# Final RMS norm: gain applied on ScalarE into a reused buffer, last square moved to VectorE, closing multiply done in chunk pairs

A Trainium2 kernel in raw Bass, reviewed for correctness before it was run.

## The reference

~~~python
import jax, jax.numpy as jnp
from jax import lax
import numpy as np
D_MODEL = 1024
BATCH = 1
SEQ = 256
DEPTH = 2
DEC_BATCH = 8
DEC_SEQ = 1
PAST_LEN = 2048
PAGE_SIZE = 128
POOL_WIDTH = D_MODEL // 2
POOL_WINDOWS = (2, 4, 8, 16)
POOL_GROUPS = len(POOL_WINDOWS)
POOL_GROUP_DIM = POOL_WIDTH // POOL_GROUPS
POOL_BUF = max(POOL_WINDOWS) - 1
RET_HEADS = 8
RET_HEAD_DIM = 64
RET_WIDTH = RET_HEADS * RET_HEAD_DIM
RET_CHUNK = 128
ROPE_THETA = 10000.0
MIX_WIDTH = POOL_WIDTH + RET_WIDTH
IN_WIDTH = POOL_WIDTH + 4 * RET_WIDTH
D_FF = 2816
N_EXPERTS = 8
TOP_K = 2
D_FF_EXPERT = 1408
N_DENSE = (DEPTH + 1) // 2
N_MOE = DEPTH // 2
PLE_DIM = 256
NORM_EPS = 1e-6
kernel_name = "hymba_pool_retention_moe_step"
def rmsnorm(x, g):
    xf = x.astype(jnp.float32)
    y = xf * lax.rsqrt(jnp.mean(xf * xf, axis=-1, keepdims=True) + NORM_EPS)
    return (y * g.astype(jnp.float32)).astype(x.dtype)
def rope(x, pos):
    half = RET_HEAD_DIM // 2
    inv = ROPE_THETA ** (-jnp.arange(half, dtype=jnp.float32) / half)
    ang = pos.astype(jnp.float32)[:, None] * inv[None, :]
    cos = jnp.cos(ang)[None, :, None, :]
    sin = jnp.sin(ang)[None, :, None, :]
    xf = x.astype(jnp.float32)
    x1, x2 = xf[..., :half], xf[..., half:]
    return jnp.concatenate([x1 * cos - x2 * sin, x1 * sin + x2 * cos], axis=-1)
def pool_mixer(u, buf, pos0, w_pool, scale):
    B, L, _ = u.shape
    xp = jnp.concatenate([buf.astype(u.dtype), u], axis=1)
    c = jnp.cumsum(xp.astype(jnp.float32), axis=1)
    c = jnp.pad(c, ((0, 0), (1, 0), (0, 0)))
    end = c[:, POOL_BUF + 1:POOL_BUF + 1 + L]
    pos = pos0 + jnp.arange(L)
    means = []
    for g, w in enumerate(POOL_WINDOWS):
        sl = slice(g * POOL_GROUP_DIM, (g + 1) * POOL_GROUP_DIM)
        s = end[:, :, sl] - c[:, POOL_BUF + 1 - w:POOL_BUF + 1 - w + L, sl]
        cnt = jnp.minimum(pos + 1, w).astype(jnp.float32)[None, :, None]
        means.append(s / cnt)
    mean = jnp.concatenate(means, axis=-1)
    d = (mean - u.astype(jnp.float32)).reshape(B, L, POOL_GROUPS, POOL_GROUP_DIM)
    y = jnp.einsum('blgc,gcd->blgd', d, w_pool.astype(jnp.float32)).reshape(B, L, POOL_WIDTH)
    y = y * scale.astype(jnp.float32)
    return y, xp[:, -POOL_BUF:]
def retention(q, k, v, S0):
    B, L, H, D = q.shape
    C = RET_CHUNK if L % RET_CHUNK == 0 else L
    n = L // C
    log_g = jnp.log1p(-jnp.power(2.0, -5.0 - jnp.arange(H, dtype=jnp.float32)))
    idx = jnp.arange(C, dtype=jnp.float32)
    rel = idx[:, None] - idx[None, :]
    dmask = jnp.where(rel >= 0, jnp.exp(log_g[:, None, None] * jnp.maximum(rel, 0.0)), 0.0)
    xi = jnp.exp(log_g[None, :] * (idx[:, None] + 1.0))
    zeta = jnp.exp(log_g[None, :] * (C - 1.0 - idx)[:, None])
    g_c = jnp.exp(log_g * C)
    def to_chunks(t):
        return t.reshape(B, n, C, H, D).swapaxes(0, 1)
    def step(S, qkv):
        qc, kc, vc = qkv
        sc = jnp.einsum('bnhd,bmhd->bhnm', qc, kc) * dmask[None]
        inner = jnp.einsum('bhnm,bmhe->bnhe', sc, vc)
        cross = jnp.einsum('bnhd,bhde->bnhe', qc, S) * xi[None, :, :, None]
        S = S * g_c[None, :, None, None] + jnp.einsum('bmhd,bmhe->bhde', kc * zeta[None, :, :, None], vc)
        return S, inner + cross
    S, o = lax.scan(step, S0.astype(jnp.float32), (to_chunks(q), to_chunks(k), to_chunks(v)))
    return o.swapaxes(0, 1).reshape(B, L, H, D), S
def mixer(hn, buf, S, pos0, w_in, w_pool, pool_scale, w_o):
    B, L, _ = hn.shape
    z = jnp.einsum('bld,de->ble', hn, w_in)
    u = z[..., :POOL_WIDTH]
    q, k, v, g = jnp.split(z[..., POOL_WIDTH:], 4, axis=-1)
    pos = pos0 + jnp.arange(L)
    q = rope(q.reshape(B, L, RET_HEADS, RET_HEAD_DIM), pos)
    k = rope(k.reshape(B, L, RET_HEADS, RET_HEAD_DIM), pos) * (RET_HEAD_DIM ** -0.5)
    v = v.reshape(B, L, RET_HEADS, RET_HEAD_DIM).astype(jnp.float32)
    o, S_new = retention(q, k, v, S)
    mu = jnp.mean(o, axis=-1, keepdims=True)
    var = jnp.mean(jnp.square(o - mu), axis=-1, keepdims=True)
    o = ((o - mu) * lax.rsqrt(var + NORM_EPS)).reshape(B, L, RET_WIDTH)
    o = o * jax.nn.silu(g.astype(jnp.float32))
    pool_out, buf_new = pool_mixer(u, buf, pos0, w_pool, pool_scale)
    mix = jnp.concatenate([pool_out, o], axis=-1).astype(hn.dtype)
    return jnp.einsum('ble,ed->bld', mix, w_o), buf_new, S_new.astype(S.dtype)
def swiglu(x, wg, wu, wd):
    h = jax.nn.silu(jnp.einsum('bld,df->blf', x, wg)) * jnp.einsum('bld,df->blf', x, wu)
    return jnp.einsum('blf,fd->bld', h, wd)
def moe(x, w_router, wg, wu, wd):
    logits = jnp.einsum('bld,de->ble', x.astype(jnp.float32), w_router.astype(jnp.float32))
    vals, idx = lax.top_k(logits, TOP_K)
    wts = jax.nn.softmax(vals, axis=-1)
    gates = jnp.sum(jax.nn.one_hot(idx, N_EXPERTS, dtype=jnp.float32) * wts[..., None], axis=-2)
    y = jnp.zeros(x.shape, jnp.float32)
    for e in range(N_EXPERTS):
        y = y + gates[..., e:e + 1] * swiglu(x, wg[e], wu[e], wd[e]).astype(jnp.float32)
    return y.astype(x.dtype)
def layer(i, h, p_l, buf, S, pos0, norm1, w_in, w_pool, pool_scale, w_o, norm2,
          ffn_w_gate, ffn_w_up, ffn_w_down, moe_router, moe_w_gate, moe_w_up, moe_w_down,
          w_ple, w_ple_gate):
    mix, buf_new, S_new = mixer(rmsnorm(h, norm1[i]), buf, S, pos0, w_in[i], w_pool[i], pool_scale[i], w_o[i])
    h = h + mix
    hn = rmsnorm(h, norm2[i])
    j = i // 2
    if i % 2 == 0:
        f = swiglu(hn, ffn_w_gate[j], ffn_w_up[j], ffn_w_down[j])
    else:
        f = moe(hn, moe_router[j], moe_w_gate[j], moe_w_up[j], moe_w_down[j])
    h = h + f
    gate = jax.nn.sigmoid(jnp.einsum('bld,de->ble', h, w_ple_gate[i]).astype(jnp.float32))
    e = jnp.einsum('blp,pd->bld', p_l, w_ple[i]).astype(jnp.float32)
    h = h + (gate * e).astype(h.dtype)
    return h, buf_new, S_new
def setup_inputs(seed: int = 0) -> dict:
    key = jax.random.key(seed)
    ks = jax.random.split(key, 24)
    f32 = jnp.float32
    nrm = lambda k, s, sc: jax.random.normal(k, s, f32) * sc
    return {
        "x_prompt": nrm(ks[0], (BATCH, SEQ, D_MODEL), 1.0),
        "x_sample": nrm(ks[1], (DEC_BATCH, DEC_SEQ, D_MODEL), 1.0),
        "state_pool": nrm(ks[2], (DEPTH, DEC_BATCH, POOL_BUF, POOL_WIDTH), 1.0),
        "state_ret": nrm(ks[3], (DEPTH, DEC_BATCH, RET_HEADS, RET_HEAD_DIM, RET_HEAD_DIM), 0.5),
        "p_prompt": nrm(ks[4], (DEPTH, BATCH, SEQ, PLE_DIM), 1.0),
        "p_sample": nrm(ks[5], (DEPTH, DEC_BATCH, DEC_SEQ, PLE_DIM), 1.0),
        "norm1": 1.0 + nrm(ks[6], (DEPTH, D_MODEL), 0.05),
        "w_in": nrm(ks[7], (DEPTH, D_MODEL, IN_WIDTH), D_MODEL ** -0.5),
        "w_pool": nrm(ks[8], (DEPTH, POOL_GROUPS, POOL_GROUP_DIM, POOL_GROUP_DIM), POOL_GROUP_DIM ** -0.5),
        "pool_scale": 1.0 + nrm(ks[9], (DEPTH, POOL_WIDTH), 0.1),
        "w_o": nrm(ks[10], (DEPTH, MIX_WIDTH, D_MODEL), MIX_WIDTH ** -0.5),
        "norm2": 1.0 + nrm(ks[11], (DEPTH, D_MODEL), 0.05),
        "ffn_w_gate": nrm(ks[12], (N_DENSE, D_MODEL, D_FF), D_MODEL ** -0.5),
        "ffn_w_up": nrm(ks[13], (N_DENSE, D_MODEL, D_FF), D_MODEL ** -0.5),
        "ffn_w_down": nrm(ks[14], (N_DENSE, D_FF, D_MODEL), D_FF ** -0.5),
        "moe_router": nrm(ks[15], (N_MOE, D_MODEL, N_EXPERTS), D_MODEL ** -0.5),
        "moe_w_gate": nrm(ks[16], (N_MOE, N_EXPERTS, D_MODEL, D_FF_EXPERT), D_MODEL ** -0.5),
        "moe_w_up": nrm(ks[17], (N_MOE, N_EXPERTS, D_MODEL, D_FF_EXPERT), D_MODEL ** -0.5),
        "moe_w_down": nrm(ks[18], (N_MOE, N_EXPERTS, D_FF_EXPERT, D_MODEL), D_FF_EXPERT ** -0.5),
        "w_ple": nrm(ks[19], (DEPTH, PLE_DIM, D_MODEL), PLE_DIM ** -0.5),
        "w_ple_gate": nrm(ks[20], (DEPTH, D_MODEL, D_MODEL), D_MODEL ** -0.5),
        "final_norm": 1.0 + nrm(ks[21], (D_MODEL,), 0.05),
    }
def reference(x_prompt, x_sample, state_pool, state_ret, p_prompt, p_sample, norm1, w_in, w_pool,
              pool_scale, w_o, norm2, ffn_w_gate, ffn_w_up, ffn_w_down, moe_router, moe_w_gate,
              moe_w_up, moe_w_down, w_ple, w_ple_gate, final_norm):
    hp, hs = x_prompt, x_sample
    Bp = x_prompt.shape[0]
    pool_p, ret_p, pool_s, ret_s = [], [], [], []
    for i in range(DEPTH):
        buf0 = jnp.zeros((Bp, POOL_BUF, POOL_WIDTH), x_prompt.dtype)
        S0 = jnp.zeros((Bp, RET_HEADS, RET_HEAD_DIM, RET_HEAD_DIM), x_prompt.dtype)
        hp, bp, sp = layer(i, hp, p_prompt[i], buf0, S0, 0, norm1, w_in, w_pool, pool_scale, w_o, norm2,
                           ffn_w_gate, ffn_w_up, ffn_w_down, moe_router, moe_w_gate, moe_w_up, moe_w_down,
                           w_ple, w_ple_gate)
        hs, bs, ss = layer(i, hs, p_sample[i], state_pool[i], state_ret[i], PAST_LEN, norm1, w_in, w_pool,
                           pool_scale, w_o, norm2, ffn_w_gate, ffn_w_up, ffn_w_down, moe_router, moe_w_gate,
                           moe_w_up, moe_w_down, w_ple, w_ple_gate)
        pool_p.append(bp); ret_p.append(sp); pool_s.append(bs); ret_s.append(ss)
    y_prompt = rmsnorm(hp, final_norm)
    y_sample = rmsnorm(hs, final_norm)
    return (y_prompt, y_sample, jnp.stack(pool_p), jnp.stack(ret_p), jnp.stack(pool_s), jnp.stack(ret_s))
_drawn_inputs = setup_inputs
def setup_inputs(seed=0):
    import zlib
    import numpy as np
    out = dict(_drawn_inputs(seed))
    spreads = {}
    factors = {}
    for name, (base, spread) in spreads.items():
        noise = np.random.default_rng([zlib.crc32(name.encode()), seed]).standard_normal(out[name].shape)
        drawn = base * np.exp(spread * noise) if base else spread * noise
        out[name] = __import__('jax').numpy.asarray(drawn.astype(out[name].dtype))
    for name, factor in factors.items():
        out[name] = (out[name] * factor).astype(out[name].dtype)
    return out
~~~

## The kernel before

This version passed the check below.

Parts that the change does not touch are left out, as marked.

~~~python
from contextlib import ExitStack
import numpy as np
import concourse.bass as bass
from concourse import mybir
F32 = mybir.dt.float32
F32R = mybir.dt.float32r
I32 = mybir.dt.int32
ALU = mybir.AluOpType
ACT = mybir.ActivationFunctionType
AX_X = mybir.AxisListType.X
P = 128
D = 1024
DC = D // P
NP = 256
NS = 8
T = NP + NS
DEPTH = 2
POOL_W = 512
PC = POOL_W // P
WINDOWS = (2, 4, 8, 16)
BUF = 15
HEADS, HD = 8, 64
RC = 512 // P
FF = 2816
NE = 8
FE = 1408
PLE = 256
EPS = 1e-6
PAST = 2048
CAP = 96
CH = 128
STEPS = ((0, 512), (512, 512), (1024, 384))
PAD = 16
LANE = 32
UNIT = 2048
AHEAD = 2
LOW_COLS, HIGH_COLS = 17408, 7168
LANDINGS = 16
LOOK = 5632
CONST = {}
# ... lines 41 to 47 left out
NCONST = _at
FIRST_CONST = P + 1
# ... lines 50 to 102 left out
Z_ORDER = ((512, "q"), (1024, "k"), (1536, "v"), (0, "u"), (2048, "g"))
W_IN = [("w_in", 0, DC, at + 256 * j, 256) for at, _ in Z_ORDER for j in range(2)]
W_O = [("w_o", 0, DC, 256 * j, 256) for j in range(4)]
PLEU = [("w_ple", 0, 2, 0, D)] + [("w_ple_gate", 0, DC, 256 * j, 256) for j in range(4)]
EC = FE // P
GROUPS = (EC + 1) // 2
# ... lines 109 to 120 left out
PART, PART_CHUNKS, PART_FULL = part_units()
PART_UNITS = len(PART)
STEP_UNITS, STEP_CHUNKS, STEP_FULL = 2 * PART_UNITS, 2 * PART_CHUNKS, 2 * PART_FULL
assert FF == 2 * FE
GU_UNITS = 2 * DC
DOWN = EC
PHASES = [("gu", 0)]
# ... lines 128 to 130 left out
MOE_AT, MOE_COLS = {}, []
# ... lines 132 to 134 left out
FF_UNITS = (STEP_UNITS, len(MOE_COLS))
PLE_FULL = DC - 1 + 4
U_MIX, A_MIX, F_MIX = [0], [0], [0]
U_WO, U_FF, U_PLE, A_WO, A_FF, A_PLE, F_FF = [], [], [], [], [], [], []
# ... lines 139 to 149 left out
N_UNITS = U_MIX[DEPTH]
U_EMB = (U_PLE[0], U_FF[1] - 1)
PART_COLS = [(DC if kind != "down" else EC) * w * P for kind, _, w, _, _ in PART]
COLS, LOADS = [], []
# ... lines 154 to 183 left out
LOW_RING = ring([sum(COLS[u:u + n]) for u, n in LOADS], LOW_COLS)
HIGH_AT, HIGH_LAST = zip(*ring(COLS, HIGH_COLS, U_FF[0] + PART_UNITS + 2 * GROUPS))
LOW_AT, LANDING, LOAD_AFTER = [], [], []
# ... lines 187 to 202 left out
SPLIT_AT = split_table()
# ... lines 204 to 222 left out
CHUNK_FULL = chunk_table()
PARTS_AT = {0: 0, 1: 8, 2: 16, 3: 24, 5: 32}
SQUARES_AT = {1: 0, 3: 8, 4: 16, 6: 24}
GAIN = {0: 0, 1: 2, 3: 1}
NORM_STAGE = {(0, "norm2"): 1, (1, "norm1"): 3, (2, "norm1"): 6}
NORM_ORDER = {(0, "norm1"): 0} | {k: i + 1 for i, k in enumerate(NORM_STAGE)}
AFTER = [["norm1"], [], [], [], [], [],
# ... lines 230 to 234 left out
ROPE_AFTER = {4: 0, 5: 1}
LAST = (["norm2"], ["tr0", "tr2", "tr4", "lg", "lt", "tr5", "rt", "pos", "tr1", "tr3", "over"])
TOKEN_ORDER = (0, 2, 4, 5, 1, 3)
LANES = {"o0": 2, "o1": 2, "S": 2, "va": RC}
SIDE, FULL = {}, {}
# ... lines 240 to 251 left out
SIDE_MOE = _at
HID_ORDER = ((0, 1, 2),) + ((2, 0, 1),) * (NE - 1)
PAIRS, STEPS_IN = NE // 2, DC // 2
VALS = NE + 2
BY_DMA = NE - 2
SPARE = T + CAP
GATHER_AFTER = {1: 0, 5: 1, 7: 2, 9: 3}
HID_AFTER = {3: (2, 0), 7: (1,)}
FIRST_GATHER_AFTER = {1: 2, 3: 3}
FIRST_RG_AFTER = 9
RG_AFTER = 10
FIRST_HID_AFTER = {2: 0, 3: 1, 4: 2}
SUM_AFTER = {11: (0, 1), 12: (2, 3), 13: (4, 5), 14: (6, 7)}
LAST_SCATTER_AFTER = {3: (0, 1), 5: (2, 3), 7: (4, 5), 9: (6, 7)}
# ... lines 266 to 269 left out
OVER_PE, OVER_DVE = 1 + EC + DC, 2 + EC + DC
def program(nc, t):
    with ExitStack() as ctx:
# ... lines 273 to 279 left out
        def sem(name):
            return ctx.enter_context(nc.semaphore(name))
# ... lines 282 to 309 left out
        S = place("S", [P, NS, RC, HD])
# ... lines 311 to 368 left out
        assert cur[0] <= mix_at, (cur[0], mix_at)
        xel = moe("xel", [P, DC, 2, CAP], F32R)
        pick = moe("pick", [P, 3, 2, CAP], F32R)
        hh = moe("hh", [P, 14, CAP], F32R)
        hl = moe("hl", [P, 14, CAP], F32R)
        assert cur[0] <= mix_at + 8 * DC * T, (cur[0], mix_at)
        dead = 16512 + 4 * CONST["cos"][0]
        assert CONST["zeta"][0] - CONST["cos"][0] >= 2 * D
        yh = place("yh", [P, D], F32R, dead)
        yl = place("yl", [P, D], F32R, dead + 4 * D)
        ys = [place(f"ys{a}", [P, D], F32, dead + 4 * a * D) for a in range(2)]
        owt = place("owt", [P, 2, EC * P], F32, arena)
        ohid = place("ohid", [P, EC, T], F32, arena + 8 * EC * P)
        assert 8 * EC * P + 4 * EC * T <= 8 * 3 * D
        osg = place("osg", [P, T], F32, dead)
        orow = place("orow", [P, T], F32, dead + 4 * 512)
        ocol = place("ocol", [P, 3], F32, dead + 8 * 512)
        hg = place("hg", [P, DC, T], F32, x_at)
        BLK = ((0, P), (1, P), (2, NS))
        bank = [ctx.enter_context(nc.psum_tensor(f"bank{i}", [P, 512], F32)) for i in range(8)]
        raw_landed = [sem(f"raw_landed{i}") for i in range(LANDINGS)]
        hi_ready, lo_ready, unit_used = sem("hi_ready"), sem("lo_ready"), sem("unit_used")
        x_in, gains_in, top_in = [sem(f"x_in{i}") for i in range(4)], sem("gains_in"), sem("top_in")
        first_in, const_in, layer_in = sem("first_in"), sem("const_in"), sem("layer_in")
        first_hi, first_lo, first_sq, first_sums = sem("first_hi"), sem("first_lo"), sem("first_sq"), sem("first_sums")
        still = sem("still")
        pool_kept, state_out, y_out = sem("pool_kept"), sem("state_out"), sem("y_out")
        acc_full, acc_free = sem("acc_full"), sem("acc_free")
        side_full, side_free = sem("side_full"), sem("side_free")
        part_hi, part_lo, sq_ready, ss_added = sem("part_hi"), sem("part_lo"), sem("sq_ready"), sem("ss_added")
        std_ready = sem("std_ready")
        zeroed, cosed, roped, silu_g = sem("zeroed"), sem("cosed"), sem("roped"), sem("silu_g")
        s_decayed, s_ready, qm_ready = sem("s_decayed"), sem("s_ready"), sem("qm_ready")
        qkp_ready, vsm_ready = sem("qkp_ready"), sem("vsm_ready")
        qxi_ready, wsummed, d_ready = sem("qxi_ready"), sem("wsummed"), sem("d_ready")
        osq_ready, og_ready, stdv_ready = sem("osq_ready"), sem("og_ready"), sem("stdv_ready")
        mix_hi, mix_lo = sem("mix_hi"), sem("mix_lo")
        silu_f, scaled_f, f_hi, f_lo = sem("silu_f"), sem("scaled_f"), sem("f_hi"), sem("f_lo")
        ple_hi, ple_lo, ge_ready, gated = sem("ple_hi"), sem("ple_lo"), sem("ge_ready"), sem("gated")
        upper_ready, moe_zeroed, hg_ready = sem("upper_ready"), sem("moe_zeroed"), sem("hg_ready")
        dm_ready, sig_ready, routed, rowstd = sem("dm_ready"), sem("sig_ready"), sem("routed"), sem("rowstd")
        xt_hi, y_ready, trow_in = sem("xt_hi"), sem("y_ready"), sem("trow_in")
        pick_ready, rgv_ready, rg_full, rg_ready = sem("pick_ready"), sem("rgv_ready"), sem("rg_full"), sem("rg_ready")
        ga_full, xe_hi, xe_lo = sem("ga_full"), sem("xe_hi"), sem("xe_lo")
        sgate_ready, hid_ready = sem("sgate_ready"), sem("hid_ready")
        tr_full, hh_ready, hl_ready = sem("tr_full"), sem("hh_ready"), sem("hl_ready")
        y_hi, y_lo, pickt_ready, sc_full, h_added = sem("y_hi"), sem("y_lo"), sem("pickt_ready"), sem("sc_full"), sem("h_added")
        over_ready = sem("over_ready")
        o_landed = [sem("o_landed0"), sem("o_landed1")]
        o_mean, o_std, o_norm = sem("o_mean"), sem("o_std"), sem("o_norm")
        o_used, o_silu, o_done, o_scaled = sem("o_used"), sem("o_silu"), sem("o_done"), sem("o_scaled")
        xt_out, xg_in, rows_ready = sem("xt_out"), [sem("xg_in0"), sem("xg_in1")], sem("rows_ready")
        sum_clear, sum_added, sum_in = sem("sum_clear"), sem("sum_added"), sem("sum_in")
        swapped, v_out, vb_in = [sem("swapped0"), sem("swapped1")], sem("v_out"), [sem("vb_in0"), sem("vb_in1")]
        kv_ready, sbd_ready = sem("kv_ready"), sem("sbd_ready")
        o_mh, o_ml = sem("o_mh"), sem("o_ml")
        dve_step, pool_step = sem("dve_step"), sem("pool_step")
        def C(name, rows=P):
            a, n = CONST[name]
            return const[0:rows, a:a + n]
        ident, mean = C("ident"), C("mean")
        decay = C("decay").rearrange("p (a c n) -> p a c n", a=2, c=RC)
        xi = C("xi").rearrange("p (c n) -> p c n", c=RC)
        wsel = C("wsel", NS * BUF).rearrange("p (g b) -> p g b", g=PC)
        def side_bank(l, name):
            if name == "over":
                return 7
            return 4 + (SIDE[l, name] - (SIDE[1, "tr0"] if l == 1 and name in LAST[1] else 0)) % 4
        def chunk_full(eng, n):
            by_unit, count = CHUNK_FULL[n]
            eng.wait_ge(unit_used if by_unit else acc_full, count)
        def h_final(eng, stage, m):
            if stage == 0:
                eng.wait_ge(gains_in, 16)
                eng.wait_ge(x_in[m // 2], 16)
            else:
# ... lines 445 to 447 left out
                if stage in (3, 6):
                    eng.wait_ge(gated, DC * (stage == 6) + m + 1)
                    return
                first = {1: A_WO[0], 2: A_PLE[0] - DC, 4: A_WO[1]}[stage]
# ... lines 452 to 461 left out
        tokens = nc.dram_tensor("tokens", [T, D], F32, kind="Internal").ap()
        summed = nc.dram_tensor("summed", [SPARE, D], F32, kind="Internal").ap()
        v_rows = nc.dram_tensor("v_rows", [2, NS, RC * HD], F32, kind="Internal").ap()
# ... lines 465 to 476 left out
        def _(sp):
# ... lines 478 to 549 left out
            for j in range(4):
                sp.wait_ge(y_ready, 2 * j + 2)
                sp.dma_start(t["y"][:, 2 * j:2 * j + 2, :], h[:, 2 * j:2 * j + 2, :]).then_inc(y_out, 16)
            sp.wait_ge(y_out, 64)
        @block.tensor
        def _(pe):
# ... lines 556 to 562 left out
            def chunk(at, n, u, k, w, m, xhi, xlo, row_ready=None):
# ... lines 564 to 566 left out
                H = unit_hi(u).rearrange("p (k w) -> p k w", k=k)
                L = unit_lo(u).rearrange("p (k w) -> p k w", k=k)
# ... lines 569 to 582 left out
            def first_pair(u):
                H = unit_hi(u).rearrange("p (k w) -> p k w", k=DC)
                L = unit_lo(u).rearrange("p (k w) -> p k w", k=DC)
# ... lines 586 to 598 left out
            def two_chunks(u, n, xhi, xlo, before):
                pe.wait_ge(lo_ready, u + 1)
                H = unit_hi(u).rearrange("p (k w) -> p k w", k=DC)
                L = unit_lo(u).rearrange("p (k w) -> p k w", k=DC)
# ... lines 603 to 610 left out
            def four_chunks(u, n, before, norm, norm_after):
                for first_row, rows in ((0, 6), (6, 2)):
                    for c in range(4):
# ... lines 614 to 616 left out
                        H = unit_hi(u + c // 2).rearrange("p (k w) -> p k w", k=DC)
                        L = unit_lo(u + c // 2).rearrange("p (k w) -> p k w", k=DC)
# ... lines 619 to 649 left out
            def logits(chunks):
                i = SIDE[1, "lg"]
                pe.wait_ge(side_free, i - 3)
                for c in chunks:
                    pe.wait_ge(hg_ready, c + 1)
                    mm = pe.matmul(bank[side_bank(1, "lg")][0:NE, 0:T], wr[:, c, :], hg[:, c, :], start=(c == 0), stop=(c == DC - 1))
                return mm
            def state_products(l, b):
                pe.wait_ge(s_decayed, RC * (l + 1))
                pe.wait_ge(qm_ready, 2 * (l + 1))
                for s in range(NS):
                    for c in range(RC):
                        a = 2 * (s * RC + c)
                        mm = pe.matmul(b[0:HD, a:a + 2], S[:, s, c, :], qm[:, s, c, :], start=True, stop=True)
                return mm
            def side_step(l, name):
                i = SIDE[l, name]
                if i >= 4:
                    pe.wait_ge(side_free, i - 3)
                b = bank[side_bank(l, name)]
                if name in ("norm1", "norm2"):
                    pe.wait_ge(first_in, 16)
                    if l + i == 0:
                        for c in range(4):
                            pe.wait_ge(first_sums, c + 1)
                            mm = pe.matmul(b[:, 0:T], mean, first[:, 2 * c, :], start=(c == 0), stop=(c == 3))
                    elif l == DEPTH:
                        pe.wait_ge(ss_added, SQUARES_AT[6] + DC - 2)
                        pe.matmul(b[:, 0:T], mean, ssum[:, :], start=True, stop=False)
                        for m in (DC - 2, DC - 1):
                            pe.wait_ge(sq_ready, SQUARES_AT[6] + m + 1)
                            mm = pe.matmul(b[:, 0:T], mean, sq[:, m % 2, :], start=False, stop=(m == DC - 1))
                    else:
                        pe.wait_ge(ss_added, SQUARES_AT[NORM_STAGE[l, name]] + DC)
                        mm = pe.matmul(b[:, 0:T], mean, ssum[:, :], start=True, stop=True)
                elif name[:2] in ("kt", "vt"):
                    blk = int(name[2])
                    if name[0] == "k":
                        pe.wait_ge(roped, 2 * (l + 1))
                    else:
                        pe.wait_ge(acc_free, A_MIX[l] + 12)
                    for c in range(RC):
                        src = qk[:, 1, c, :] if name[0] == "k" else v[:, c, :]
                        mm = pe.transpose(b[:, c * P:(c + 1) * P], src[:, blk * CH:(blk + 1) * CH], ident)
                elif name == "vs":
                    pe.wait_ge(const_in, 64)
                    pe.wait_ge(acc_free, A_MIX[l] + 12)
                    for c in range(RC):
                        mm = pe.transpose(b[0:NS, c * P:(c + 1) * P], v[:, c, NP:T], ident)
                elif name[:2] == "sc":
# ... lines 700 to 702 left out
                    for c in range(RC):
                        for hp in range(2):
                            rows = slice(hp * HD, (hp + 1) * HD)
                            mm = pe.matmul(bank[side_bank(l, f"{name[:3]}{hp}")][:, c * CH:(c + 1) * CH],
                                           qk[rows, 1, c, blk:blk + CH], qk[rows, 0, c, blk:blk + CH], start=True, stop=True)
                            if c == RC - 1 and hp == 0:
                                mm.then_inc(side_full, 1)
# ... lines 710 to 775 left out
                elif name == "rt":
                    pe.wait_ge(ss_added, SQUARES_AT[4] + DC)
                    for j, w in BLK:
                        mm = pe.matmul(b[0:w, j:j + 1], ssum[:, j * P:j * P + w], mean[:, 0:1], start=True, stop=True)
# ... lines 780 to 839 left out
            def scatter(e, m):
# ... lines 841 to 852 left out
                pe.matmul(b[:, 0:T], yh[0:CAP, own], pickT[0:CAP, :], start=True, stop=False)
                pe.matmul(b[:, 0:T], yl[0:CAP, own], pickT[0:CAP, :], start=False, stop=True).then_inc(sc_full, 1)
            def gate_up(e, i):
                u = U_FF[1] + MOE_AT["gu", e] + i
# ... lines 857 to 863 left out
                H, L = unit_hi(u), unit_lo(u)
                X, Y = xeh[:, k, e % 2, :], xel[:, k, e % 2, :]
# ... lines 866 to 879 left out
            def down(e, i):
                u = U_FF[1] + MOE_AT["d", e] + i
                pe.wait_ge(lo_ready, u + 1)
                H, L = unit_hi(u), unit_lo(u)
# ... lines 884 to 894 left out
                X, Y = hh[:, hid_slot(e, i), :], hl[:, hid_slot(e, i), :]
# ... lines 896 to 983 left out
            for l in range(DEPTH):
# ... lines 985 to 995 left out
                for first_row in (0, PC):
                    for m in range(4):
                        u, n = U_WO[l] + m // 2, A_WO[l] + m
                        H = unit_hi(u).rearrange("p (k w) -> p k w", k=DC)
                        L = unit_lo(u).rearrange("p (k w) -> p k w", k=DC)
# ... lines 1001 to 1029 left out
                else:
                    overflow = experts()
                    with pe.If(overflow > 0):
                        pe.wait_ge(h_added, DC * (NE - BY_DMA + 1))
                        pe.matmul(bank[3][:, 0:T], mean, ssum[:, :], start=True, stop=True).then_inc(o_mean, 1)
                        pe.wait_ge(o_norm, 1 + DC)
                        with pe.Fori(0, NE) as e:
# ... lines 1037 to 1047 left out
        def _(act):
            def hi(u):
                i = LANDING[u]
                act.wait_ge(raw_landed[i % LANDINGS], 16 * (i // LANDINGS + 1))
                if HIGH_LAST[u] >= 0:
                    act.wait_ge(unit_used, HIGH_LAST[u] + 1)
                act.activation(unit_hi(u), unit_raw(u), ACT.Copy).then_inc(hi_ready, 1)
            def ahead(u):
                if u + AHEAD < N_UNITS:
                    hi(u + AHEAD)
            def part(stage, m):
                dst = xh if stage in GAIN else mh
                scale = gains[:, GAIN[stage], m:m + 1] if stage in GAIN else 1.0
                act.activation(dst[:, m, :], h[:, m, :], ACT.Copy, scale=scale).then_inc(part_hi, 1)
            def square(stage, m):
                n = SQUARES_AT[stage] + m
                if n >= 2:
                    act.wait_ge(ss_added, n - 1)
                act.activation(sq[:, n % 2, :], h[:, m, :], ACT.Square).then_inc(sq_ready, 1)
            def finish_one(stage, m):
                h_final(act, stage, m)
                if stage in PARTS_AT:
                    part(stage, m)
                square(stage, m)
            def finish_pair(stage, first):
                for m in (first, first + 1):
                    h_final(act, stage, m)
                    if stage in PARTS_AT:
                        part(stage, m)
                for m in (first, first + 1):
                    square(stage, m)
            def token_hi(i):
                j, half = divmod(i, 2)
                w = BLK[j][1]
                act.wait_ge(side_full, FULL[1, f"tr{i}"])
                if j == 2:
                    act.wait_ge(moe_zeroed, 2)
                act.activation(xth[0:w, j, half * 512:(half + 1) * 512], bank[side_bank(1, f"tr{i}")][0:w, :],
                               ACT.Copy).then_inc(xt_hi, 1)
            def gate(l, m):
                n = A_PLE[l] + 8 + m
# ... lines 1089 to 1092 left out
            def emb_out(m):
                chunk_full(act, A_PLE[1] + m)
                act.activation(esb[1][:, m, :], bank[(A_PLE[1] + m) % 4][:, 0:T], ACT.Copy).then_inc(acc_free, 1)
            def norm(l, name):
                act.wait_ge(first_in, 16)
                act.wait_ge(side_full, FULL[l, name])
                i = SIDE[l, name] % 4
                act.activation(rstd[:, :], bank[4 + i][:, 0:T], ACT.Sqrt, bias=C("eps")).then_inc(std_ready, 1)
            def silu_g_part(l, c):
                act.wait_ge(acc_free, A_MIX[l] + 16 + c + 1)
                act.activation(sg[:, c, :], sg[:, c, :], ACT.Silu).then_inc(silu_g, 1)
            def feed_forward():
                for half in range(2):
                    n = Count(half)
                    for i, (kind, c, w, a, _) in enumerate(PART):
# ... lines 1108 to 1110 left out
                        for m in range(w):
# ... lines 1112 to 1114 left out
                            elif kind == "up":
                                act.wait_ge(acc_free, n.chunk + (a + m + 1))
                                act.activation(fh[:, c + m, :], hv[:, m, :], ACT.Copy).then_inc(f_hi, 1)
            def split_next(u):
                for v in SPLIT_AT.get(u, ()):
                    hi(v)
            def gathered(p, i, b):
                act.wait_ge(ga_full, STEPS_IN * p + i + 1)
                if p == 0:
                    act.activation(xeh[:, 2 * i:2 * i + 2, :, :].rearrange("p c a s -> p (c a s)"), b[:, 0:4 * CAP],
                                   ACT.Copy).then_inc(xe_hi, 1)
                else:
                    act.activation(xeh[:, i % 2 * 4:i % 2 * 4 + 4, i // 2, :],
                                   b[:, 0:4 * CAP].rearrange("p (c s) -> p c s", c=4), ACT.Copy).then_inc(xe_hi, 1)
            def hid_hi(e, s, b):
                n = STEPS[s][1] // P
                at = hid_slot(e, 4 * s)
                act.wait_ge(tr_full, hid_turn(e, s) + 1)
                act.activation(hh[:, at:at + n, :].rearrange("p c s -> p (c s)"), b[:, 0:n * CAP],
                               ACT.Copy).then_inc(hh_ready, 1)
            def silu_gate(e):
                act.wait_ge(rg_ready, e // 2 + 1)
                act.wait_ge(unit_used, U_FF[1] + MOE_AT["gu", e] + GU_UNITS - 2)
                for s, (lo, n) in enumerate(STEPS):
                    act.activation(hid[0:CAP, lo:lo + n], bank[s][0:CAP, 0:n], ACT.Silu,
                                   scale=rgs[0:CAP, e // 2 % 2, e % 2, 0:1]).then_inc(sgate_ready, 1)
            def y_out_hi(e):
                act.wait_ge(unit_used, U_FF[1] + MOE_AT["d", e] + DOWN)
# ... lines 1143 to 1145 left out
                for half in range(2):
                    act.activation(dst[0:CAP, half * 512:(half + 1) * 512], bank[y_bank(e) + half][0:CAP, :], ACT.Copy,
                                   scale=rgs[0:CAP, e // 2 % 2, e % 2, 1 + e:2 + e]).then_inc(y_hi, 1)
            def experts():
                for i in range(2):
                    gathered(0, i, bank[6 + i])
                for kind, e in PHASES:
                    for i in range(GU_UNITS if kind == "gu" else DOWN):
                        split_next(U_FF[1] + MOE_AT[kind, e] + i)
                        if kind == "gu":
                            if e == 0 and i in FIRST_GATHER_AFTER:
                                g = FIRST_GATHER_AFTER[i]
                                gathered(0, g, bank[6 + g % 2])
                                if g == STEPS_IN - 1:
                                    act.wait_ge(dm_ready, 1)
                                    act.activation(w1[:, :], dm[:, :], ACT.Sigmoid)
                                    act.activation(w2[:, :], dm[:, :], ACT.Sigmoid, scale=-1.0).then_inc(sig_ready, 1)
                            if e == 1 and i in FIRST_HID_AFTER:
                                s = FIRST_HID_AFTER[i]
# ... lines 1165 to 1179 left out
            def hi_half(u, half):
                act.wait_ge(raw_landed[LANDING[u]] if u or half else top_in, 16)
                act.activation(unit_half(whi, u, half, HIGH_AT), unit_half(raw, u, half),
                               ACT.Copy).then_inc(hi_ready if half else first_hi, 1)
            act.dma_start(gains[:, :, :], t["gains"]).then_inc(gains_in, 16)
            for i in range(4):
                act.dma_start(h[:, 2 * i:2 * i + 2, :], t["x"][:, 2 * i:2 * i + 2, :]).then_inc(x_in[i], 16)
# ... lines 1187 to 1198 left out
            for l in range(DEPTH):
                for j in range(10):
# ... lines 1201 to 1203 left out
                    if j == 7:
                        act.wait_ge(layer_in, 64 * (l + 1))
                        for c in range(RC):
                            act.activation(S[:, :, c, :], S[:, :, c, :], ACT.Copy,
                                           scale=C("gamma")[:, c:c + 1]).then_inc(s_decayed, 1)
                    if j == 8:
                        silu_g_part(l, 0)
# ... lines 1211 to 1223 left out
                for g in range(PC):
                    act.wait_ge(side_full, FULL[l, f"wp{g}"])
                    act.activation(mh[:, g, :], bank[side_bank(l, f"wp{g}")][:, 0:T], ACT.Copy,
                                   scale=pscale[:, l, g:g + 1]).then_inc(mix_hi, 1)
                silu_g_part(l, 3)
                act.activation(warm[:, :], C("eps", 1), ACT.Sqrt)
                act.wait_ge(side_full, FULL[l, "va"])
                act.activation(rvar[:, :], bank[side_bank(l, "va")][:, 0:T], ACT.Sqrt, bias=C("eps")).then_inc(stdv_ready, 1)
                for c in range(RC):
                    act.wait_ge(side_free, SIDE[l, f"rb{c}"] + 1)
                    act.activation(mh[:, PC + c, :], og[:, c, :], ACT.Copy).then_inc(mix_hi, 1)
                act.wait_ge(s_ready, 2 * (l + 1))
                act.activation(ph[:, :, :].rearrange("p a n -> p (a n)"), pin[:, :, :].rearrange("p a n -> p (a n)"),
                               ACT.Copy).then_inc(ple_hi, 1)
                for j in range(4):
                    ahead(U_WO[l] + j + (l and j == 3))
# ... lines 1240 to 1242 left out
                    if l and j == 2:
                        act.wait_ge(state_out, 128)
                        act.activation(upperr[:, :], C("upper"), ACT.Copy).then_inc(upper_ready, 1)
                        for i in (0, 2, 4):
                            token_hi(i)
                if l == 0:
                    act.wait_ge(state_out, 64)
                if l:
# ... lines 1251 to 1266 left out
                    with act.If(act.value_load(flag[0:1, 0:1], min_val=0, max_val=2 * T) > 0):
                        act.wait_ge(o_mean, 1)
                        act.activation(rstd[:, :], bank[3][:, 0:T], ACT.Sqrt, bias=C("eps")).then_inc(o_std, 1)
                        with act.Fori(0, NE) as e:
                            for i in range(EC):
                                act.wait_ge(o_used, e * OVER_PE + (i + 2))
                                act.activation(osg[:, :], bank[0][:, 0:T], ACT.Silu).then_inc(o_silu, 1)
                        act.wait_ge(o_done, NE * OVER_DVE)
                        for m in range(DC):
                            act.activation(mh[:, m, :], h[:, m, :], ACT.Copy).then_inc(o_mh, 1)
                else:
                    feed_forward()
                    for m in range(DC):
                        h_final(act, 2, m)
                        part(2, m)
                if l == 0:
                    ahead(U_PLE[l])
                for j in range(4):
                    gate(l, 2 * j)
                    ahead(U_PLE[l] + 1 + j)
                    if l and j >= 2:
                        finish_one(6, 2 * j)
                    gate(l, 2 * j + 1)
                    if j == 3:
                        act.activation(rstd[0:1, 0:1], rstd[0:1, 0:1], ACT.Sqrt)
                    if not (l and j >= 2):
                        finish_one(6 if l else 3, 2 * j)
                    finish_one(6 if l else 3, 2 * j + 1)
            norm(DEPTH, "norm1")
        @block.vector
        def _(dve):
            steps = 0
            def step(ins):
                nonlocal steps
                steps += 1
                ins.then_inc(dve_step, 1)
                dve.wait_ge(dve_step, steps)
            def lo(u):
                dve.wait_ge(hi_ready, u + 1)
                dve.tensor_tensor(unit_lo(u), unit_raw(u), unit_hi(u).bitcast(F32), ALU.subtract).then_inc(lo_ready, 1)
            def ahead(u):
                if u + AHEAD < N_UNITS:
                    lo(u + AHEAD)
            def finish(stage, m):
                n = PARTS_AT[stage] + m
                dve.wait_ge(part_hi, n + 1)
                if stage in GAIN:
                    dve.scalar_tensor_tensor(out=xl[:, m, :], in0=h[:, m, :], scalar=gains[:, GAIN[stage], m:m + 1],
                                             in1=xh[:, m, :].bitcast(F32), op0=ALU.mult,
                                             op1=ALU.subtract).then_inc(part_lo, 1)
                else:
                    dve.tensor_tensor(ml[:, m, :], h[:, m, :], mh[:, m, :].bitcast(F32), ALU.subtract).then_inc(part_lo, 1)
            def feed_forward():
                for half in range(2):
                    n = Count(half)
                    for i, (kind, c, w, a, full) in enumerate(PART):
# ... lines 1323 to 1325 left out
                        for m in range(w):
# ... lines 1327 to 1331 left out
                            if kind == "gate":
                                dve.tensor_tensor(tg[:, m, :], b, rstd[:, :], ALU.mult).then_inc(acc_free, 1)
                            elif kind == "up":
                                dve.wait_ge(scaled_f, n.hidden + (c + m + 1))
# ... lines 1336 to 1346 left out
            def side_step(l, name):
                if name in ("norm1", "norm2"):
                    dve.wait_ge(std_ready, NORM_ORDER[l, name] + 1)
                    dve.reciprocal(rstd[:, :], rstd[:, :]).then_inc(side_free, 1)
                    dve.wait_ge(side_free, SIDE[l, name] + 1)
                    return
# ... lines 1353 to 1430 left out
            def z_chunk(l, c):
# ... lines 1432 to 1438 left out
                else:
                    dve.tensor_tensor(dst, bank[n % 4][:, 0:T], rstd[:, :], ALU.mult).then_inc(acc_free, 1)
            def pool_diff(l, g):
                dve.wait_ge(wsummed, PC * l + g + 1)
# ... lines 1443 to 1450 left out
            def gate_add(l, m):
                dve.wait_ge(acc_free, A_PLE[l] + 8 + m + 1)
                dve.tensor_tensor(esb[l][:, m, :], esb[l][:, m, :], sgp[:, m % 2, :], ALU.mult).then_inc(ge_ready, 1)
                dve.wait_ge(ge_ready, DC * l + m + 1)
                dve.tensor_tensor(h[:, m, :], h[:, m, :], esb[l][:, m, :], ALU.add).then_inc(gated, 1)
            def ple_out(l, m):
                n = A_PLE[l] + m
# ... lines 1458 to 1475 left out
            def route():
# ... lines 1477 to 1488 left out
                dve.tensor_tensor(selr[:, :, :], r["sel"][:, :, :],
                                  C("valid").unsqueeze(2).to_broadcast([P, 3, NE]), ALU.mult).then_inc(routed, 1)
                token_lo(5)
                side(1, "rt")
# ... lines 1493 to 1632 left out
            def over_expert(e):
                dve.tensor_copy(ocol[:, :].unsqueeze(2), r["over"][:, :, bass.ds(e, 1)]).then_inc(o_done, 1)
                dve.wait_ge(o_used, e * OVER_PE + 1)
                dve.tensor_copy(orow[:, :], bank[2][:, 0:T]).then_inc(o_done, 1)
# ... lines 1637 to 1655 left out
            for l in range(DEPTH):
# ... lines 1657 to 1682 left out
                for j in range(4):
                    if l and j == 0:
                        ahead(U_WO[l] + j)
                    for m in (2 * j, 2 * j + 1):
# ... lines 1687 to 1689 left out
                        if l:
                            dve.wait_ge(acc_free, A_WO[1] + m + 1)
                            dve.tensor_scalar(hg[:, m, :], h[:, m, :], gains[:, 3, m:m + 1], None, ALU.mult).then_inc(hg_ready, 1)
                    if l == 0 and j < 3 or l and j:
                        ahead(U_WO[l] + j + (l and j == 3))
# ... lines 1695 to 1704 left out
                else:
                    route()
                    experts()
                    with dve.If(dve.value_load(flag[0:1, 0:1], min_val=0, max_val=2 * T) > 0):
                        dve.wait_ge(o_std, 1)
                        dve.reciprocal(rstd[:, :], rstd[:, :]).then_inc(o_norm, 1)
                        dve.wait_ge(o_norm, 1)
                        for m in range(DC):
                            dve.tensor_tensor(hg[:, m, :], hg[:, m, :], rstd[:, :], ALU.mult).then_inc(o_norm, 1)
                        with dve.Fori(0, NE) as e:
                            over_expert(e)
                        for m in range(DC):
                            dve.wait_ge(o_mh, m + 1)
                            dve.tensor_tensor(ml[:, m, :], h[:, m, :], mh[:, m, :].bitcast(F32), ALU.subtract).then_inc(o_ml, 1)
                if l == 0:
                    for m in range(DC):
                        ple_out(0, m)
                        finish(2, m)
                        if m == 3:
                            ahead(U_PLE[0])
                for j in range(4):
                    gate_add(l, 2 * j)
                    if l or j < 3:
                        ahead(U_PLE[l] + 1 + j)
                    gate_add(l, 2 * j + 1)
                    if l == 0:
                        if j == 3:
                            ahead(U_PLE[0] + 1 + j)
                        for m in (2 * j, 2 * j + 1):
                            finish(3, m)
            side_step(DEPTH, "norm1")
            for m in range(DC):
                dve.scalar_tensor_tensor(out=h[:, m, :], in0=h[:, m, :], scalar=gains[:, 4, m:m + 1], in1=rstd[:, :],
                                         op0=ALU.mult, op1=ALU.mult).then_inc(y_ready, 1)
        @block.gpsimd
        def _(pool):
            steps = 0
            def step(ins):
                nonlocal steps
                steps += 1
                ins.then_inc(pool_step, 1)
                pool.wait_ge(pool_step, steps)
            def add_square(stage, m):
                n = SQUARES_AT[stage] + m
                pool.wait_ge(sq_ready, n + 1)
                if m == 0:
                    pool.tensor_copy(ssum[:, :], sq[:, n % 2, :]).then_inc(ss_added, 1)
                else:
                    pool.wait_ge(ss_added, n)
                    pool.tensor_tensor(ssum[:, :], ssum[:, :], sq[:, n % 2, :], ALU.add).then_inc(ss_added, 1)
            def square_sum(stage):
                for m in range(DC):
                    add_square(stage, m)
            def feed_forward():
                for half in range(2):
                    n = Count(half)
                    for f in range(EC):
                        pool.wait_ge(silu_f, n.hidden + (f + 1))
                        pool.tensor_tensor(tg[:, f % 2, :], tg[:, f % 2, :], rstd[:, :], ALU.mult).then_inc(scaled_f, 1)
            def gather(p):
                for a in range(2):
# ... lines 1766 to 1778 left out
            def experts():
# ... lines 1780 to 1792 left out
                for j, w in BLK:
                    pool.dma_start(xt[0:w, j, :], summed[j * P:j * P + w, :]).then_inc(sum_in, 16)
            pool.memset(sq[:, 0, :], 0.0).then_inc(still, 1)
            for m in range(5):
                pool.wait_ge(x_in[m // 2], 16)
# ... lines 1798 to 1804 left out
            for l in range(DEPTH):
                if l:
                    pool.wait_ge(gated, DC)
                    pool.wait_ge(state_out, 64)
                pool.memset(upad[:, :, 0:PAD], 0.0).then_inc(zeroed, 1)
# ... lines 1810 to 1902 left out
_OUTS = {"y": [P, DC, T], "new_pool_prompt": [DEPTH, 1, BUF, POOL_W],
         "new_ret_prompt": [DEPTH, 1, HEADS, HD, HD], "new_pool_sample": [DEPTH, NS, BUF, POOL_W],
         "new_ret_sample": [DEPTH, P, NS, RC, HD]}
def kernel(**inputs):
# ... lines 1907 to 1945 left out
    t = {k: nc.dram_tensor(f"in_{k}", list(x.shape), F32, kind="ExternalInput").ap() for k, x in arrays.items()}
    t |= {k: nc.dram_tensor(f"out_{k}", s, F32, kind="ExternalOutput").ap() for k, s in _OUTS.items()}
# ... lines 1948 to 1955 left out
~~~

## The change

The change shortens the serial tail after the last per-layer-embedding gate. ScalarE multiplies each finished chunk of `h` by the final-norm gain ahead of time, into the space of `hg`, which is dead by then. VectorE squares the last chunk itself as soon as it has added it, so the mean on TensorE no longer waits for ScalarE's square of that chunk. Once the reciprocal is ready, four two-chunk multiplies by `rstd` produce the output.

~~~diff
--- before.py
+++ after.py
@@ -383,8 +383,10 @@
         osg = place("osg", [P, T], F32, dead)
         orow = place("orow", [P, T], F32, dead + 4 * 512)
         ocol = place("ocol", [P, 3], F32, dead + 8 * 512)
         hg = place("hg", [P, DC, T], F32, x_at)
+        weighted = hg
+        last_sq = place("last_sq", [P, T], F32, dead)
         BLK = ((0, P), (1, P), (2, NS))
         bank = [ctx.enter_context(nc.psum_tensor(f"bank{i}", [P, 512], F32)) for i in range(8)]
         raw_landed = [sem(f"raw_landed{i}") for i in range(LANDINGS)]
         hi_ready, lo_ready, unit_used = sem("hi_ready"), sem("lo_ready"), sem("unit_used")
@@ -413,8 +415,9 @@
         sgate_ready, hid_ready = sem("sgate_ready"), sem("hid_ready")
         tr_full, hh_ready, hl_ready = sem("tr_full"), sem("hh_ready"), sem("hl_ready")
         y_hi, y_lo, pickt_ready, sc_full, h_added = sem("y_hi"), sem("y_lo"), sem("pickt_ready"), sem("sc_full"), sem("h_added")
         over_ready = sem("over_ready")
+        last_ready, hw_ready = sem("last_ready"), sem("hw_ready")
         o_landed = [sem("o_landed0"), sem("o_landed1")]
         o_mean, o_std, o_norm = sem("o_mean"), sem("o_std"), sem("o_norm")
         o_used, o_silu, o_done, o_scaled = sem("o_used"), sem("o_silu"), sem("o_done"), sem("o_scaled")
         xt_out, xg_in, rows_ready = sem("xt_out"), [sem("xg_in0"), sem("xg_in1")], sem("rows_ready")
@@ -675,11 +678,12 @@
                             mm = pe.matmul(b[:, 0:T], mean, first[:, 2 * c, :], start=(c == 0), stop=(c == 3))
                     elif l == DEPTH:
                         pe.wait_ge(ss_added, SQUARES_AT[6] + DC - 2)
                         pe.matmul(b[:, 0:T], mean, ssum[:, :], start=True, stop=False)
-                        for m in (DC - 2, DC - 1):
-                            pe.wait_ge(sq_ready, SQUARES_AT[6] + m + 1)
-                            mm = pe.matmul(b[:, 0:T], mean, sq[:, m % 2, :], start=False, stop=(m == DC - 1))
+                        pe.wait_ge(sq_ready, SQUARES_AT[6] + DC - 1)
+                        pe.matmul(b[:, 0:T], mean, sq[:, (DC - 2) % 2, :], start=False, stop=False)
+                        pe.wait_ge(last_ready, 1)
+                        mm = pe.matmul(b[:, 0:T], mean, last_sq[:, :], start=False, stop=True)
                     else:
                         pe.wait_ge(ss_added, SQUARES_AT[NORM_STAGE[l, name]] + DC)
                         mm = pe.matmul(b[:, 0:T], mean, ssum[:, :], start=True, stop=True)
                 elif name[:2] in ("kt", "vt"):
@@ -1063,8 +1067,10 @@
                 n = SQUARES_AT[stage] + m
                 if n >= 2:
                     act.wait_ge(ss_added, n - 1)
                 act.activation(sq[:, n % 2, :], h[:, m, :], ACT.Square).then_inc(sq_ready, 1)
+            def weigh(m):
+                act.activation(weighted[:, m, :], h[:, m, :], ACT.Copy, scale=gains[:, 4, m:m + 1]).then_inc(hw_ready, 1)
             def finish_one(stage, m):
                 h_final(act, stage, m)
                 if stage in PARTS_AT:
                     part(stage, m)
@@ -1285,14 +1291,20 @@
                     gate(l, 2 * j)
                     ahead(U_PLE[l] + 1 + j)
                     if l and j >= 2:
                         finish_one(6, 2 * j)
+                        if j == 3:
+                            for m in range(2 * j + 1):
+                                weigh(m)
                     gate(l, 2 * j + 1)
                     if j == 3:
                         act.activation(rstd[0:1, 0:1], rstd[0:1, 0:1], ACT.Sqrt)
                     if not (l and j >= 2):
                         finish_one(6 if l else 3, 2 * j)
-                    finish_one(6 if l else 3, 2 * j + 1)
+                    if l == 0 or j < 3:
+                        finish_one(6 if l else 3, 2 * j + 1)
+            h_final(act, 6, DC - 1)
+            weigh(DC - 1)
             norm(DEPTH, "norm1")
         @block.vector
         def _(dve):
             steps = 0
@@ -1731,12 +1743,15 @@
                         if j == 3:
                             ahead(U_PLE[0] + 1 + j)
                         for m in (2 * j, 2 * j + 1):
                             finish(3, m)
+            dve.wait_ge(gated, 2 * DC)
+            dve.tensor_tensor(last_sq[:, :], h[:, DC - 1, :], h[:, DC - 1, :], ALU.mult).then_inc(last_ready, 1)
             side_step(DEPTH, "norm1")
-            for m in range(DC):
-                dve.scalar_tensor_tensor(out=h[:, m, :], in0=h[:, m, :], scalar=gains[:, 4, m:m + 1], in1=rstd[:, :],
-                                         op0=ALU.mult, op1=ALU.mult).then_inc(y_ready, 1)
+            dve.wait_ge(hw_ready, DC)
+            for m in range(0, DC, 2):
+                dve.tensor_tensor(h[:, m:m + 2, :], weighted[:, m:m + 2, :], rstd[:, :].unsqueeze(1).to_broadcast([P, 2, T]),
+                                  ALU.mult).then_inc(y_ready, 2)
         @block.gpsimd
         def _(pool):
             steps = 0
             def step(ins):
~~~

## The check

The check is the build for the chip, then a run in the instruction-level simulator with its race detector on. The run must end, and the outputs must be finite and agree with the reference within bounds. The ways it can end:

A. it passes
B. a data race: two accesses to the same memory (SBUF, PSUM or DRAM) that nothing orders, a PSUM bank conflict among them
C. a semaphore race: a wait that different increments can meet, or an increment or clear that is not ordered with a wait and can change what the wait sees
D. deadlock or hang: instructions wait on each other for ever, whether the build finds the cycle, the simulator stops, or the run times out
E. NaN or inf turns up in an output or on the way
F. wrong values: finite, but they differ from the reference by more than the check allows
G. a read of memory that was never written or still holds another tile's data, or an access out of bounds
H. the build refuses the kernel: no space, an operand or instruction that the hardware rules do not allow, or a check of the builder such as low-precision accumulation
I. the chip stops the program with an error

## The review, before the run

**Square counts.** For l = 1, ScalarE now squares chunks 0 to 6 only.
- j = 0 and 1 do two each, j = 2 does 4 and 5, and j = 3 does 6. The guard `if l == 0 or j < 3` drops chunk 7.
- `sq_ready` therefore ends at 24 + 7 = 31, and the matmul waits for `SQUARES_AT[6] + DC - 1` = 31.
- Chunk 6 has n = 30, so it lies in slot 0, which matches `sq[:, (DC - 2) % 2, :]`.
- The pool adds six squares (`ss_added` 30), so nothing visible needs a 32nd.

**`last_sq`.** It sits at `dead`, under `yh`, `ys[0]` and `osg`.
- VectorE writes it after `dve.wait_ge(gated, 2 * DC)`. That wait also orders its read of `h[:, 7]` after its own add.
- The earlier readers of those bytes include the scatter matmuls (`sc_full`), the DMAs out of `ys`, and rope. All finish before `h` leaves the experts, which precedes every layer-1 `gated`.
- All 128 rows are written before TensorE reads them behind `last_ready`.

**`weighted` = `hg` at `x_at`.**
- The overflow branch reads `hg` after the experts, so no MoE buffer and not `esb[1]` can lie on it.
- In layer 0, stage 3 writes `xh` while `sgp`, `sq`, `mh` and `ml` are live. Those are therefore disjoint from `x_at`, if `xh` starts there as the name suggests.
- The router's matmuls on `hg` end long before `gated`.
- ScalarE has waited for `gated` ≥ 15 before chunks 0 to 6, and `h_final(act, 6, DC - 1)` waits for 16 before chunk 7.
- `range(2 * j + 1)` at j = 3 gives 7 weighs and one follows, so `hw_ready` reaches 8 = DC.

**Writing `h`.** Squares 0 to 5 are covered by the pool, square 6 by TensorE, and the weighs by `hw_ready`. VectorE's own read for `last_sq` is ordered by the chain `last_ready`, `side_full`, `std_ready`. The reciprocal is followed by the wait on `side_free`.

**Output.** `y_ready` goes 2, 4, 6, 8 and SP waits for 2j + 2. One engine alone increments it. An increment of 2 on a compute instruction is unusual: the Trainium skill's page "Trainium Kernel Development and Optimization" says compute semaphores step by 1. Still, `then_inc` takes a value, and no rule shown makes the builder refuse 2.

**Shapes and numerics.** The `[P, 2, T]` multiply with `rstd` broadcast by a zero step is a legal three-dimensional pattern with one start partition. The product is still (h · gain) · rstd in fp32. `last_sq` is F32 like `sq`.

**Progress.** The weighs wait on nothing. Gate 7 needs only its TensorE chunk and a free `sgp` slot. `last_sq` needs gate 7, and TensorE's norm needs `last_sq`. There is no cycle.

**Least trusted place.** The table warm-up `act.activation(rstd[0:1, 0:1], rstd[0:1, 0:1], ACT.Sqrt)` carries no semaphore, and `norm` later overwrites those bytes on the same engine.
- Before, square 7 came after the warm-up, and TensorE waited for it (`sq_ready` 32). The wait on `side_full` in `norm` thus also proved the warm-up complete.
- Now TensorE waits for square 6 and for `last_ready`, which reaches back only to gate 7. Both precede the warm-up, so only ScalarE's program order separates the two writes.
- The Trainium skill's page "VectorE: DVE Perf Modes" documents a hazard for a same-engine read after write. This is a write after write, and a write after read, on an in-order queue, with `weigh(7)` and three waits between.
- VectorE reads `rstd` only after `std_ready` from the second write.
- A detector that ignores program order even for two writes would report it. The values cannot suffer.

Chances: A 66%, B 18%, C 2%, D 2%, E 1%, F 3%, G 2%, H 5%, I 1%.

Forecast: A

## The result

The version failed with a data race.

~~~text
RaceCondition: Single-core race (core 0)
WRITE(rstd_62) without proper synchronization with prior op WRITE(rstd_62) which is Activation instruction #657, but this WRITE is only synchronized with Activation instructions through #656.
Prior Instruction I-9021 : ACT Activation out=[dt.float32@rstd_62_set:[[264, 1], [1, 1]]] in=[dt.float32@rstd_62_set:[[264, 1], [1, 1]], 0, 1, 0] func=ActivationFunctionType.Sqrt 
Current Instruction I-9026 : ACT Activation wait:S[side_full]>=85 out=[dt.float32@rstd_62_set:[[264, 128], [1, 264]]] in=[dt.float32@bank4_set:[[512, 128], [1, 264]], dt.float32@const_49_set+128:[[2838, 128], [1, 1]], 1, 0] func=ActivationFunctionType.Sqrt  update:S[std_ready]++1
~~~

## The repair

A later version passed the same check. Against the failing version:

~~~diff
--- before.py
+++ after.py
@@ -1291,19 +1291,19 @@
                     gate(l, 2 * j)
                     ahead(U_PLE[l] + 1 + j)
                     if l and j >= 2:
                         finish_one(6, 2 * j)
                         if j == 3:
                             for m in range(2 * j + 1):
                                 weigh(m)
                     gate(l, 2 * j + 1)
                     if j == 3:
-                        act.activation(rstd[0:1, 0:1], rstd[0:1, 0:1], ACT.Sqrt)
+                        act.activation((warm if l else rstd)[0:1, 0:1], gains[0:1, 4, 0:1] if l else rstd[0:1, 0:1], ACT.Sqrt)
                     if not (l and j >= 2):
                         finish_one(6 if l else 3, 2 * j)
                     if l == 0 or j < 3:
                         finish_one(6 if l else 3, 2 * j + 1)
             h_final(act, 6, DC - 1)
             weigh(DC - 1)
             norm(DEPTH, "norm1")
         @block.vector
         def _(dve):
~~~

## Why

**The fault.** Two ScalarE instructions write `rstd`, and after the change no semaphore orders them. The first is the table warm-up, `act.activation(rstd[0:1, 0:1], rstd[0:1, 0:1], ACT.Sqrt)`, which increments nothing. The second is the activation in `norm(DEPTH, "norm1")`, which writes all of `rstd` and increments `std_ready`. The one-element output in the tool's prior instruction is the warm-up. The 128 by 264 output from bank 4, with `wait:S[side_full]>=85`, is the norm.

**Why it was ordered before.** At l = 1, j = 3 ScalarE issued `gate(l, 7)`, the warm-up, and then `finish_one(6, 7)` with square 7.
- TensorE's norm step waited for `sq_ready` at `SQUARES_AT[6] + m + 1` with m = 7, that is 24 + 8 = 32, which is square 7's increment.
- The matmul raised `side_full`, and `norm` waits for that.
- Square 7 comes after the warm-up on ScalarE, so the wait covered the warm-up too. That protection was incidental.

**What the change did.** `if l == 0 or j < 3` drops square 7, which leaves TensorE waiting for two things on account of the last two chunks.
- One is `sq_ready` at `SQUARES_AT[6] + DC - 1` = 31, which is square 6, before `gate(l, 7)`.
- The other is `last_ready`, raised by VectorE after `dve.wait_ge(gated, 2 * DC)`. The 16th `gated` needs gate 7's result and nothing later from ScalarE.

The newest ScalarE instruction proved finished when `side_full` arrives is therefore the one just before the warm-up. That is what the message says: the warm-up is #657, and the write is synchronized only through #656. The body of `gate` is left out, but in printed order its last instruction precedes the warm-up.

`h_final(act, 6, DC - 1)` waits for the same `gated` and adds no coverage. `weigh(DC - 1)` follows the warm-up and increments `hw_ready`, but only VectorE waits for that, after the norm.

**The repair.** One line changes. At l = 1 the warm-up writes `warm[0:1, 0:1]` and reads `gains[0:1, 4, 0:1]`. It no longer touches `rstd`, so the two instructions have no bytes in common. This cures the conflict instead of hiding it: no order is needed between these two ScalarE instructions once they have no bytes in common.

The new output place removes the reported write after write. The new input place removes the read of `rstd` that the norm would otherwise overwrite with the same lack of order. The report names only the write after write; whether the check would also have reported the read was not run. At l = 0 the `else` arms keep the old instruction; there both last squares still follow the warm-up.

Everything else in the change stayed as it was and passed: `last_sq`, `weighted` over `hg`, the paired multiplies and `y_ready` raised by 2. None of these is a fault in itself; moving the last square away from ScalarE is what exposed the warm-up.

An ordering repair, such as `act.wait_ge(hw_ready, DC)` before the final `norm`, should also serve, since `weigh(DC - 1)` follows the warm-up. It was not run.

## On a chip

Harm on a chip looks unlikely: the Trainium skill's page "PSUM — Partial Sum Buffer" calls ScalarE's queue strict FIFO, and `weigh(DC - 1)` and a wait on TensorE's result stand between the two writes. If the warm-up's write did land late, one element of `rstd` (partition 0, column 0) would be wrong and would spoil that token's outputs on that partition. The page that the review cites for its hazard measures stale same-engine reads after writes, but nothing shown measures two ScalarE writes out of order, so this rests on inference.

## The review in hindsight

The review found the cause and then forecast A. Its "Least trusted place" names both writes, says that `sq_ready` 32 used to prove the warm-up complete, and says that `last_ready` "reaches back only to gate 7". That is the tool's "through #656".

The step that went wrong is the conclusion drawn from "This is a write after write, and a write after read, on an in-order queue". It took ScalarE's program order as enough for the check, and left the contrary as "A detector that ignores program order even for two writes would report it" within the 18% given to all data races.

That assumption was not tested against the code. The kernel repeatedly makes an engine wait for its own earlier instruction: `dve.wait_ge(dve_step, steps)`, `pool.wait_ge(ss_added, n)`, `dve.wait_ge(side_free, SIDE[l, name] + 1)`. Those mostly guard reads after writes, so they are a strong hint and not proof for two writes. They do show that queue order was not being relied on in those places, and the review had just shown that the change removed the only semaphore path between these two writes.

The other areas it called safe were left in place by the repair and passed.

## What to carry to other kernels

When a change moves or drops an instruction that increments a semaphore, list what else its completion was proving: earlier instructions of the same engine without an increment may have been covered only by it. Here the race detector did not take one engine's program order as ordering two writes to the same bytes, so look for a semaphore path even inside one engine. Give a dummy instruction, such as an activation-table warm-up, its own scratch output and a constant input, so that it shares no bytes with live data; still check that the constant has landed before it is read and that other uses of the scratch are ordered with it.
